# A change to a kernel

A Trainium2 kernel in Tile for eight cores. Each change is traced through the code before it is run; then its result is given, and at the end why.

## The inputs

From the reference program:

~~~python
D_MODEL = 1024
BATCH = 1
SEQ = 512
DEPTH = 2
D_FF = 2816
N_EVEN = (DEPTH + 1) // 2
N_ODD = DEPTH // 2
S5_WIDTH = D_MODEL // 2
S5_GROUP = 16
S5_GROUPS = S5_WIDTH // S5_GROUP
S5_STATE = 64
GLA_HEADS = 4
GLA_DK = D_MODEL // 4 // GLA_HEADS
GLA_DV = D_MODEL // 2 // GLA_HEADS
GLA_RANK = 16
GLA_GATE_NORM = 16.0
RET_HEADS = 8
RET_DK = D_MODEL // RET_HEADS
RET_DV = 2 * D_MODEL // RET_HEADS
ROPE_BASE = 10000.0
CHUNK = 64
EPS = 1e-6
AB_IN = S5_WIDTH + 2 * GLA_HEADS * GLA_DK + 2 * GLA_HEADS * GLA_DV + 2 * GLA_RANK
AB_OUT = S5_WIDTH + GLA_HEADS * GLA_DV
RET_IN = 2 * RET_HEADS * RET_DK + 2 * RET_HEADS * RET_DV
RET_OUT = RET_HEADS * RET_DV
kernel_name = 'hybrid_s5_gla_retention_macaron_encoder'
_first_inputs = setup_float32
_narrow_inputs = setup_float32
~~~

The reference program's inputs, by name, type and shape, before any split over the cores:

~~~text
x: bfloat16 [1, 512, 1024]
ffn1_norm: bfloat16 [2, 1024]
ffn1_w1: bfloat16 [2, 1024, 5632]
ffn1_w2: bfloat16 [2, 2816, 1024]
mix_norm: bfloat16 [2, 1024]
ffn2_norm: bfloat16 [2, 1024]
ffn2_w1: bfloat16 [2, 1024, 5632]
ffn2_w2: bfloat16 [2, 2816, 1024]
ab_w_in: bfloat16 [1, 1024, 2080]
s5_lambda_re: bfloat16 [1, 2, 32, 64]
s5_lambda_im: bfloat16 [1, 2, 32, 64]
s5_b_re: bfloat16 [1, 2, 32, 64, 16]
s5_b_im: bfloat16 [1, 2, 32, 64, 16]
s5_c_re: bfloat16 [1, 2, 32, 16, 64]
s5_c_im: bfloat16 [1, 2, 32, 16, 64]
s5_log_dt: bfloat16 [1, 2, 32]
s5_d: bfloat16 [1, 512]
s5_w_glu: bfloat16 [1, 512, 512]
gla_w_gk: bfloat16 [1, 2, 16, 256]
gla_b_gk: bfloat16 [1, 2, 256]
gla_norm: bfloat16 [1, 512]
ab_w_out: bfloat16 [1, 1024, 1024]
ret_w_in: bfloat16 [1, 1024, 6144]
ret_norm: bfloat16 [1, 2048]
ret_w_out: bfloat16 [1, 2048, 1024]
final_norm: bfloat16 [1024]
~~~

## The kernel

This version passes the check below. Parts that the changes do not touch are left out, as marked.

~~~python
import math
import numpy as np
import ml_dtypes
from concourse import mybir
import concourse.bass as bass
BF = mybir.dt.bfloat16
F32 = mybir.dt.float32
I32 = mybir.dt.int32
ACT = mybir.ActivationFunctionType
OP = mybir.AluOpType
GROUPS = [list(range(8))]
EPS = 1e-6
MAGIC = 12582912.0
TWO_PI = 6.283185
DFF = 352
PUMP = 360
_dbg = None
def input_shard_spec():
    r = ("core_a", "core_b", "hbm")
    return {
        "ffn1_w2": (None, r, None), "ffn2_w2": (None, r, None),
        "s5_lambda_re": (None, None, r, None), "s5_lambda_im": (None, None, r, None),
        "s5_b_re": (None, None, r, None, None), "s5_b_im": (None, None, r, None, None),
        "s5_c_re": (None, None, r, None, None), "s5_c_im": (None, None, r, None, None),
        "s5_log_dt": (None, None, r), "s5_d": (None, r),
        "gla_norm": (None, r), "ret_norm": (None, r), "ret_w_out": (None, r, None),
    }
def _tables():
# ... lines 29 to 37 left out
    zout = np.zeros((128, 8, 112))
# ... lines 39 to 49 left out
    kk = np.tile(np.concatenate([np.arange(9), 8 * np.arange(64)])[None], (128, 1))
# ... lines 51 to 66 left out
def kernel(tc, ins, outs):
    nc = tc.nc
    pid = nc.partition_id()
    V, S, T = nc.vector, nc.scalar, nc.tensor
    tabs = {k: nc.inline_tensor(v, name="tab_" + k) for k, v in _tables().items()}
    out = outs[0]
    with tc.sbuf_pool(name="cst", bufs=1) as cst, tc.sbuf_pool(name="wk", bufs=2) as wk, \
# ... lines 74 to 76 left out
        def P(shape, dt=F32):
            return pmm.tile(shape, dt, name="mm")
        def Q(shape, dt=F32):
            return psm.tile(shape, dt, name="sm")
        def ld(dst, src, eng=None):
            (eng or nc.sync).dma_start(out=dst, in_=src)
        xin = cst.tile([64, 1024], BF, name="xin")
        for hf in range(2):
            ld(xin[hf * 32:(hf + 1) * 32, :], ins["x"][0, bass.ds(pid * 32 + hf * 256, 32), :])
        ident = cst.tile([128, 128], BF, name="ident")
        ld(ident[:], tabs["ident"][:, :], S)
        grow = cst.tile([56, 128], BF, name="grow")
# ... lines 89 to 92 left out
        ldt = cst.tile([128, 2, 2], BF, name="ldt")
# ... lines 94 to 97 left out
        for nm in ("s5_lambda_re", "s5_lambda_im"):
            r = cst.tile([128, 2, 2], BF, name=nm)
# ... lines 100 to 102 left out
        pieces = []
        def later(dst, src):
            n = 2
            for d in dst.shape:
                n *= d
            pieces.append((dst, src, n))
        def pump(kb, gate=None):
            left = kb * 1024
            while pieces and left > 0:
                dst, src, n = pieces.pop(0)
                dma = nc.sync.dma_start(out=dst, in_=src)
                if gate is not None:
                    tc.add_manual_dep(dma.ins, gate.ins.name,
                                      mybir.DependencyInfo(mybir.DependencyClass.Sync, mybir.DependencyReason.DATA),
                                      reason="pace loads")
                left -= n
        def load_to(t, gate):
            nm = t[:].tensor.name
            last = max([i for i, p in enumerate(pieces) if p[0].tensor.name == nm], default=-1)
            for _ in range(last + 1):
                pump(1, gate)
        def need(*tiles):
            names = {t.tensor.name if hasattr(t, "tensor") else t[:].tensor.name for t in tiles}
            while any(p[0].tensor.name in names for p in pieces):
                pump(1)
        def tile_ffn(i):
            return (cst.tile([128, 8, 704], BF, name="w1_%d" % i, tag="w1", bufs=2),
                    cst.tile([128, 3, 1024], BF, name="w2_%d" % i, tag="w2", bufs=2))
        def load_ffn(i, w1, w2, l, step=4):
            a, b = tile_ffn(i)
            for k in range(0, 8, step):
                for h in range(2):
                    later(a[:, k:k + step, h * DFF:(h + 1) * DFF],
                          w1[l, k * 128:(k + step) * 128, bass.ds(pid * DFF + h * 2816, DFF)].rearrange("(k p) f -> p k f", p=128))
            for k in range(2):
                later(b[:, k, :], w2[l, k * 128:k * 128 + 128, :])
            later(b[0:96, 2, :], w2[l, 256:352, :])
            return a, b
        ffw = [load_ffn(0, ins["ffn1_w1"], ins["ffn1_w2"], 0, 8)]
# ... lines 142 to 144 left out
        def const(nm, shape, dt):
            r = cst.tile(shape, dt, name="c_" + nm)
            later(r[:], tabs[nm][:, :].rearrange("p (a b) -> p a b", a=shape[1]) if len(shape) == 3 else tabs[nm][:, :])
            return r
        kk = cst.tile([128, 73], F32, name="c_kk")
        ld(kk[:], tabs["kk"][:, :], nc.gpsimd)
        bmat = []
        for nm in ("s5_b_re", "s5_b_im"):
            r = cst.tile([128, 2, 2, 16], BF, name=nm)
# ... lines 154 to 157 left out
        for nm in ("s5_c_re", "s5_c_im"):
            r = cst.tile([16, 2, 4, 64], BF, name=nm)
# ... lines 160 to 162 left out
        dsk = cst.tile([16, 4], BF, name="dsk")
# ... lines 164 to 166 left out
        pieces.extend(rest)
        h0 = pid // 2
        win = ins["ab_w_in"]
        wa = cst.tile([128, 8, 416], BF, name="wa")
        for c0, n, off in ((0, 64, pid * 64), (64, 32, 2048), (96, 64, pid * 64 + 1536), (160, 64, h0 * 64 + 512),
                           (224, 64, h0 * 64 + 768), (288, 64, pid * 64 + 1024), (352, 64, h0 * 256 - pid * 64 + 1088)):
            src = win[0, :, off:off + n] if isinstance(off, int) else win[0, :, bass.ds(off, n)]
            later(wa[:, :, c0:c0 + n], src.rearrange("(k p) f -> p k f", p=128))
        wgk = cst.tile([128, 128], BF, name="wgk")
        nc.gpsimd.memset(wgk[:], 0.0)
        bgk = cst.tile([128, 1], BF, name="bgk")
        for d in range(2):
            later(wgk[64 + 16 * d:80 + 16 * d, d * 64:(d + 1) * 64], ins["gla_w_gk"][0, d, :, bass.ds(h0 * 64, 64)])
            later(bgk[d * 64:(d + 1) * 64, :], ins["gla_b_gk"][0, d, bass.ds(h0 * 64, 64)].unsqueeze(1))
        gnr = cst.tile([64, 1], BF, name="gnr")
        later(gnr[:], ins["gla_norm"][0, :].unsqueeze(1))
        zout = const("zout", [128, 8, 112], BF)
        masks = const("masks", [128, 2, 128], BF)
        scan0 = const("scan0", [128, 512], F32)
        wglu = cst.tile([128, 8, 512], BF, name="wglu", tag="bigB")
        wab = cst.tile([128, 8, 1024], BF, name="wab", tag="bigA")
# ... lines 188 to 197 left out
        dec = cst.tile([128, 4, 512], BF, name="dec")
        later(dec[:], tabs["decay"][bass.ds(pid * 128, 128), :].rearrange("p (a b) -> p a b", a=4))
        rnr = cst.tile([128, 2], BF, name="rnr")
        later(rnr[:], ins["ret_norm"][0, :].rearrange("(k p) -> p k", p=128))
        ffw.append(load_ffn(2, ins["ffn1_w1"], ins["ffn1_w2"], 1, 4))
        wr = cst.tile([128, 8, 768], BF, name="wr", tag="bigA")
        for c0, n, off in ((0, 128, pid * 128), (128, 128, pid * 128 + 1024), (256, 256, pid * 256 + 2048),
                           (512, 256, pid * 256 + 4096)):
            later(wr[:, :, c0:c0 + n], ins["ret_w_in"][0, :, bass.ds(off, n)].rearrange("(k p) f -> p k f", p=128))
        wro = cst.tile([128, 2, 1024], BF, name="wro", tag="bigB")
# ... lines 208 to 210 left out
        ones = cst.tile([128, 128], BF, name="ones")
        V.memset(ones[:], 1.0 / 1024)
        xT = cst.tile([128, 2, 8, 32], F32, name="xT")
# ... lines 214 to 216 left out
        for hf in range(2):
# ... lines 218 to 220 left out
        gain = cst.tile([128, 56], F32, name="gain")
        V.tensor_copy(gain[:], gps[:])
        eps = cst.tile([128, 1], F32, name="eps")
        V.memset(eps[:], EPS)
        one11 = cst.tile([1, 1], F32, name="one11")
        V.memset(one11[:], 1.0)
        def rsqrt(E, dst, src, scale, tag):
            sh = list(dst.shape)
            m = wk.tile(sh, F32, name="rq_m" + tag)
            y = wk.tile(sh, F32, name="rq_y" + tag)
            t = wk.tile(sh, F32, name="rq_t" + tag)
            V.tensor_scalar(m[:], src, scale, EPS, OP.mult, OP.add)
            E.tensor_scalar(y[:].bitcast(I32), m[:].bitcast(I32), -0.5, 1595932665.0, OP.mult, OP.add)
            for a, b, d in ((-0.703952253, 1.6819141, y[:]), (-0.5, 1.5, dst)):
                E.tensor_tensor(t[:], y[:], y[:], OP.mult)
                if E is V:
                    E.scalar_tensor_tensor(t[:], t[:], a, m[:], OP.mult, OP.mult)
                    E.scalar_tensor_tensor(d, t[:], b, y[:], OP.add, OP.mult)
                else:
                    E.tensor_tensor(t[:], t[:], m[:], OP.mult)
                    E.tensor_scalar(t[:], t[:], a, b, OP.mult, OP.add)
                    E.tensor_tensor(d, t[:], y[:], OP.mult)
        r_own = [cst.tile([128, 32], F32, name="r_own%d" % hf) for hf in range(2)]
        def bcast(dst, src, stream, before=None, **kw):
            with tc.collective(replica_groups=GROUPS, shared_outs=[dst], sems=1, stream=stream) as cc:
                if before:
                    before()
                (r,) = cc.sems
                inc = cc.remote_dma_broadcast_einops(dst, src, remote_sem=r, **kw)
                cc.wait_inc(r, inc, acquire=[dst])
        dbg = (lambda i: _dbg("x%d" % i, xT[:].rearrange("p h c t -> p h (c t)"))) if _dbg else (lambda i: None)
        def chain(hf, gi, update, E=nc.gpsimd):
            h = wk.tile([128, 8, 32], BF, name="hn%d" % hf, bufs=1)
            ev = wk.tile([128, 8, 8, 32], BF, name="ev%d" % hf, bufs=1)
            rg = wk.tile([128, 8, 32], F32, name="rg%d" % hf, bufs=1)
            evs[hf], rgs[hf] = ev, rg
            sq = wk.tile([128, 256], BF, name="sq")
            def before():
                update()
                if hf == 1 and gi:
                    dbg({2: 0, 4: 1, 1: 2, 3: 3, 5: 4}[gi])
                V.tensor_tensor(h[:], xT[:, hf], gain[:, gi * 8:gi * 8 + 8].unsqueeze(2).to_broadcast([128, 8, 32]), OP.mult)
                S.activation(sq[:], xT[:, hf].rearrange("p c t -> p (c t)"), ACT.Square)
            bcast(ev[:], h[:], "AB"[hf], before, repeat="R p c t -> S p c R t")
            yield
            ms = Q([128, 32])
            for c in range(8):
                T.matmul(ms[:], ones[:], sq[:, c * 32:(c + 1) * 32], start=c == 0, stop=c == 7)
            def stats():
                rsqrt(E, r_own[hf][:], ms[:], 1.0, "n")
            bcast(rg[:], r_own[hf][:], "rA" if hf == 0 else "rB", stats, repeat="R p t -> S p R t")
            yield
        evs, rgs = [None, None], [None, None]
        rrow = lambda hf: rgs[hf][:].rearrange("p r t -> p (r t)")
        def scatter(hf, part):
            ss = wk.tile([128, 256], BF, name="ss%d" % hf, bufs=1)
            with tc.collective(replica_groups=GROUPS, shared_outs=[ss[:]], shared_ins=[part], sems=1, stream="AB"[hf]) as cc:
                (r,) = cc.sems
                inc = cc.remote_dma_broadcast_einops(ss[:], part, remote_sem=r, reduce="R p S f -> S p f", op=OP.add)
                cc.wait_inc(r, inc, acquire=[ss[:]], acquire_for_writing=[part])
            return ss
        def project_out(hf, w, kts, rhs, evac):
            part = wk.tile([128, 8, 8, 32], BF, name="part%d" % hf, bufs=1)
            last = len(kts) - 1
            pss = {}
            def mm(mp, u, kt):
                if mp not in pss:
                    pss[mp] = P([128, 2, 256])
                m = mp * 2 + u
                T.matmul(pss[mp][:, u, :], w[0:kts[kt], kt, m * 128:(m + 1) * 128], rhs[0:kts[kt], kt, :],
                         start=kt == 0, stop=kt == last)
# ... lines 292 to 304 left out
        sss = [None, None]
        def ffn(hf, w, hook=None):
            w1, w2 = w
            need(w1)
            ev, rr = evs[hf], rrow(hf)
            hid = wk.tile([128, 3, 256], BF, name="hid%d" % hf, bufs=1)
            for mt, mn in enumerate((128, 128, 96)):
                ps = P([128, 2, 256])
                for u in range(2):
                    if hook and u:
                        hook(-1 - mt, g)
                    for c in range(8):
                        g = T.matmul(ps[0:mn, u, :], w1[:, c, u * DFF + mt * 128:u * DFF + mt * 128 + mn],
                                 ev[:, c, :, :], start=c == 0, stop=c == 7)
                tg = wk.tile([128, 256], F32, name="tg")
                V.tensor_tensor(tg[0:mn], ps[0:mn, 0, :], rr[0:mn], OP.mult)
                sg = wk.tile([128, 256], F32, name="sg")
                fill(2)
                S.activation(sg[0:mn], tg[0:mn], ACT.Silu)
                g = V.tensor_tensor(hid[0:mn, mt, :], sg[0:mn], ps[0:mn, 1, :], OP.mult)
                if hook:
                    hook(mt, g)
                fill(4)
                yield
            need(w2)
            def evac(mp, dst, src):
                for u in range(2):
                    if mp % 2 and u and fl[0] is None:
                        V.tensor_copy(dst[:, u], src[:, u])
                    else:
                        S.activation(dst[:, u], src[:, u], ACT.Copy)
                fill(3)
            yield from project_out(hf, w2, (128, 128, 96), hid, evac)
        def upd_ffn(hf):
            def f():
                t = wk.tile([128, 8, 32], F32, name="xupd")
                ss = sss[hf][:].rearrange("p (c t) -> p c t", t=32)
                V.scalar_tensor_tensor(t[:], ss, 0.5, r_own[hf][:].unsqueeze(1).to_broadcast([128, 8, 32]), OP.mult, OP.mult)
                V.tensor_tensor(xT[:, hf], xT[:, hf], t[:], OP.add)
            return f
        def upd_ret(hf):
            def f():
                V.tensor_tensor(xT[:, hf], xT[:, hf], sss[hf][:].rearrange("p (c t) -> p c t", t=32), OP.add)
            return f
        fl = [None]
        def fill(n):
            while fl[0] is not None and n > 0:
                n -= 1
                if next(fl[0], 0) == 0:
                    fl[0] = None
        def run(g, *others):
            n = 0
            for _ in g:
                for k, o in others:
                    if n >= k:
                        next(o, None)
                n += 1
        def drain(*gs):
            for g in gs:
                for _ in g:
                    pass
        pt = {}
        def s5_prepare():
            f = lambda nm, shape, dt=F32: one.tile(shape, dt, name='s5_' + nm)
# ... lines 369 to 395 left out
            rr = one.tile([128, 4], F32, name='s5_fr0')
# ... lines 397 to 400 left out
            ph = one.tile([128, 4, 73], F32, name='s5_ph', tag='s5_ph')
            V.tensor_tensor(ph[:], u[:].unsqueeze(2).to_broadcast([128, 4, 73]), kk[:].unsqueeze(1).to_broadcast([128, 4, 73]), OP.mult)
            yield
            fs = one.tile([128, 2, 4, 73], F32, name='s5_fs', tag='s5_fs')
            rr = one.tile([128, 4, 73], F32, name='s5_fr1', tag='s5_fr')
# ... lines 406 to 411 left out
            rr = one.tile([128, 4, 73], F32, name='s5_fr2', tag='s5_fr')
# ... lines 413 to 490 left out
            wv = one.tile([128, 4, 2, 8, 16], BF, name='s5_wv', tag='s5_wv')
# ... lines 492 to 515 left out
            WV = f('WV', [128, 4, 2, 128], BF)
# ... lines 517 to 532 left out
            CA = f('CA', [128, 4, 2, 9, 16], BF)
# ... lines 534 to 589 left out
            TG = f('TG', [128, 4, 128], BF)
# ... lines 591 to 596 left out
            SN = f('SN', [128, 2, 4, 64])
# ... lines 598 to 611 left out
        def s5_core(us, snd):
# ... lines 613 to 617 left out
            U = one.tile([128, 4, 64], BF, name="U")
# ... lines 619 to 630 left out
            f = lambda nm, shape, dt=F32: one.tile(shape, dt, name="s5c_" + nm)
            a = one.tile([128, 2, 4, 64], F32, name="s5c_a", tag="s5_wv")
            b = one.tile([128, 2, 4, 64], F32, name="s5c_b", tag="s5_ph")
            cb = pt["C"].unsqueeze(1).to_broadcast([128, 2, 4, 64])
            for q in range(2):
                V.tensor_tensor(a[:, q], vp[:, q], pt["C"], OP.mult)
                V.tensor_tensor(b[:, q], vp[:, 1 - q], pt["SN"][:, q], OP.mult)
            V.tensor_tensor(a[:], a[:], b[:], OP.add)
            yield
            z = one.tile([128, 2, 4, 64], F32, name="s5c_z", tag="s5_fs")
            fl = lambda t: t[:].rearrange("p a b c -> p (a b c)")
            V.tensor_tensor_scan(fl(z), fl(pt["rho"]), fl(a), 0.0, OP.mult, OP.add)
            yield
            for q in range(2):
                V.tensor_tensor(a[:, q], z[:, q], pt["C"], OP.mult)
                V.tensor_tensor(b[:, q], z[:, 1 - q], pt["SN"][:, q], OP.mult)
            xs = pt["xs"]
            for q in range(2):
                V.tensor_tensor(xs[:, q, :, 1:65], a[:, q], b[:, q], OP.subtract)
            yield
            Y = one.tile([128, 4, 64], BF, name="Y")
            for g2 in range(2):
                rows = slice(g2 * 64, g2 * 64 + 64)
                yp = P([128, 2, 64])
                for gp in range(2):
                    g = gp * 2 + g2
                    T.matmul(yp[:, gp, :], pt["TG"][:, g, :], U[:, g, :], start=True, stop=False)
                    for d in range(2):
                        dg = d * 2 + gp
# ... lines 660 to 667 left out
            for s in range(8):
                for g in range(4):
                    T.matmul(yt[64:128, :].rearrange("p (c s) -> p s c", s=8)[:, s, :], zout[:, s, 48 - 16 * g:112 - 16 * g],
                             Y[:, g, :], start=g == 0, stop=g == 3)
            for hf in range(2):
                S.activation(snd[64:128, :, hf, :], yt[64:128, hf * 256:(hf + 1) * 256].rearrange("p (s t) -> p s t", s=8),
                             ACT.Gelu_apprx_tanh)
        def ab_proj(hf, o, ops):
            ev, rr = evs[hf], rrow(hf)
            cs_ = slice(hf * 256, hf * 256 + 256)
            t_ps = P([128, 2, 256])
            for u, (c0, n) in enumerate(((0, 96), (96, 64))):
                for c in range(8):
                    T.matmul(t_ps[0:n, u, :], wa[:, c, c0:c0 + n], ev[:, c, :, :], start=c == 0, stop=c == 7)
            qk_ps = P([128, 256])
            for c in range(8):
                T.matmul(qk_ps[:], wa[:, c, 160:288], ev[:, c, :, :], start=c == 0, stop=c == 7)
            v_ps = P([128, 2, 128])
            for u in range(2):
                for c in range(8):
                    T.matmul(v_ps[:, u, :], ev[:, c, u * 4:u * 4 + 4, :].rearrange("p r t -> p (r t)"), wa[:, c, 288:416],
                             start=c == 0, stop=c == 7)
            yield
            g = V.tensor_tensor(o["us"][:, cs_], t_ps[0:96, 0, :], rr[0:96], OP.mult)
            if hf:
                load_to(ffw[1][1], g)
            ogs = one.tile([64, 256], F32, name="ogs%d" % hf)
            V.tensor_tensor(ogs[:], t_ps[0:64, 1, :], rr[0:64], OP.mult)
            S.activation(o["sog"][:, cs_], ogs[:], ACT.Silu)
            z_ps = P([128, 256])
            T.matmul(z_ps[:], wgk[64:96, :], o["us"][64:96, cs_], start=True, stop=True)
            rt_ps = Q([128, 2])
            for u in range(2):
                T.matmul(rt_ps[:, u:u + 1], rr[0:1, u * 128:(u + 1) * 128], one11[:], start=True, stop=True)
            rt = one.tile([128, 2], F32, name="rt%d" % hf)
            V.tensor_copy(rt[:], rt_ps[:])
            qk = one.tile([128, 2, 256], F32, name="qk%d" % hf, tag="qk%d" % hf)
            for u in range(2):
                for d in range(2):
                    V.tensor_tensor(qk[d * 64:d * 64 + 64, u, :], qk_ps[u * 64:u * 64 + 64, :], rr[u * 64:u * 64 + 64], OP.mult)
            for u in range(2):
                V.tensor_scalar(o["v"][:, hf * 2 + u, :], v_ps[:, u, :], rt[:, u:u + 1], None, OP.mult)
            for u in range(2):
                r = slice(u * 64, u * 64 + 64)
                V.tensor_copy(o["vz"][r, u, hf * 2:hf * 2 + 2, :], o["v"][r, hf * 2:hf * 2 + 2, :])
            ops["z"], ops["qk"] = z_ps, qk
            yield
        def ab_half(hf, o, ops):
            cs_ = slice(hf * 256, hf * 256 + 256)
            z_ps, qk = ops["z"], ops["qk"]
            sp = one.tile([128, 256], F32, name="sp", tag="sp")
            rl = one.tile([128, 256], F32, name="rl")
            S.preload_act_table_set("natural_log_exp_and_others")
            S.activation(sp[:], z_ps[:], ACT.Abs, bias=o["bgk"][:])
            S.activation(rl[:], z_ps[:], ACT.Relu, bias=o["nbg"][:], scale=-1.0)
            S.activation(sp[:], sp[:], ACT.Exp, scale=-1.0)
            S.activation(sp[:], sp[:], ACT.Ln, bias=1.0)
            V.tensor_tensor(sp[:], sp[:], rl[:], OP.add)
            Pc = one.tile([128, 256], F32, name="Pc%d" % hf)
            V.tensor_tensor_scan(Pc[0:64, :], scan0[0:64, 0:256], sp[0:64, :], 0.0, OP.mult, OP.add)
            V.tensor_tensor_scan(Pc[64:128, ::-1], scan0[64:128, 255::-1], sp[64:128, ::-1], 0.0, OP.mult, OP.add)
            yield
            E = one.tile([128, 2, 256], F32, name="E%d" % hf, tag="E%d" % hf)
            S.activation(E[:, 1, :], Pc[:], ACT.Exp, scale=1.0 / 16)
            S.activation(E[:, 0, :], Pc[:], ACT.Exp, scale=-1.0 / 16)
            V.tensor_tensor(o["ki"][:, cs_], qk[:, 1, :], E[:, 1, :], OP.mult)
            for d in range(2):
                r = slice(d * 64, d * 64 + 64)
                V.scalar_tensor_tensor(o["qd"][r, d, cs_], qk[r, 0, :], 0.125, E[r, 0, :], OP.mult, OP.mult)
            dc = o["dc"]
            S.activation(dc[0:64, hf * 4:hf * 4 + 4], Pc[0:64, 63::64], ACT.Exp, scale=-1.0 / 16)
            S.activation(dc[64:128, 4 - hf * 4:8 - hf * 4], Pc[64:128, 192::-64], ACT.Exp, scale=-1.0 / 16)
            yield
            kt_ps = P([128, 2, 128], BF)
            for u in range(2):
                T.transpose(kt_ps[:, u, :], o["ki"][:, hf * 256 + u * 128:hf * 256 + (u + 1) * 128], ident[:])
            kit = one.tile([128, 2, 128], BF, name="kit%d" % hf)
            S.activation(kit[:], kt_ps[:], ACT.Copy)
            s_ps = P([128, 2, 2, 128])
            for u in range(2):
                us_ = slice(hf * 256 + u * 128, hf * 256 + (u + 1) * 128)
                for d in range(2):
                    T.matmul(s_ps[:, d, u, :], o["ki"][:, us_], o["qd"][:, d, us_], start=True, stop=True)
            g = V.tensor_tensor(o["sm"][:, hf], s_ps[:], masks[:].unsqueeze(2).to_broadcast([128, 2, 2, 128]), OP.mult)
            yield
            for c in range(hf * 4, hf * 4 + 4):
                u = (c // 2) % 2
                for d in range(2):
                    n = c if d == 0 else 7 - c
                    T.matmul(o["kv"][n // 4][d * 64:d * 64 + 64, n % 4, :], kit[:, u, d * 64:d * 64 + 64],
                             o["vz"][:, c % 2, c // 2, :], start=True, stop=True)
            yield
        def ab_state(o, snd):
            U = one.tile([128, 8, 128], F32, name="Ust", tag="Ust")
            Tb = one.tile([128, 8, 128], BF, name="Tb", tag="Tb")
            o_ps = P([128, 512])
            for tt in range(4):
                for d in range(2):
                    T.matmul(o_ps[:, tt * 128:(tt + 1) * 128], o["v"][:, tt, :], o["sm"][:, tt // 2, d, tt % 2, :],
                             start=tt == 0 and d == 0, stop=False, skip_group_check=True)
            for n in range(7):
                kv = o["kv"][n // 4][:, n % 4, :]
                if n == 0:
                    V.tensor_copy(U[:, 0, :], kv)
                else:
                    V.scalar_tensor_tensor(U[:, n, :], U[:, n - 1, :], o["dc"][:, n - 1:n], kv, OP.mult, OP.add)
                S.activation(Tb[:, n + 1, :], U[:, n, :], ACT.Copy, scale=o["dc"][:, n:n + 1])
                if n % 2:
                    yield
            for c in (3, 4, 2, 5, 1, 6, 0, 7):
                q_ = slice(c * 64, c * 64 + 64)
                for d in range(2):
                    n = c if d == 0 else 7 - c
                    if n:
                        T.matmul(o_ps[:, q_], Tb[:, n, :], o["qd"][:, d, q_], start=False, stop=d == 1 or c == 7, skip_group_check=True)
            yield
            sq = one.tile([128, 512], BF, name="gsq", tag="sp")
            S.activation(sq[:], o_ps[:], ACT.Square)
            gg = one.tile([64, 512], F32, name="gg", tag="qk1")
            V.scalar_tensor_tensor(gg[:], o_ps[0:64, :], o["gn"][:], o["sog"][:], OP.mult, OP.mult)
            m_ps = P([128, 512])
            T.matmul(m_ps[:], ones[:], sq[:], start=True, stop=True)
            ln = one.tile([64, 512], F32, name="gln", tag="E0")
            S.activation(ln[:], m_ps[0:64, :], ACT.Ln, scale=8.0, bias=eps[0:64])
            S.activation(ln[:], ln[:], ACT.Exp, scale=-0.5)
            yield
            for hf in range(2):
                cs_ = slice(hf * 256, hf * 256 + 256)
                V.tensor_tensor(snd[0:64, :, hf, :], gg[:, cs_].rearrange("p (s t) -> p s t", t=32),
                                ln[:, cs_].rearrange("p (s t) -> p s t", t=32), OP.mult)
            yield
        def ab_consts():
            need(wa, wgk, bgk, gnr, zout, masks, scan0)
            o = {
                "us": one.tile([96, 512], BF, name="us"), "sog": one.tile([64, 512], F32, name="sog"),
                "v": one.tile([128, 4, 128], BF, name="v_sb"), "ki": one.tile([128, 512], BF, name="ki"),
                "qd": one.tile([128, 2, 512], BF, name="qd"), "vz": one.tile([128, 2, 4, 128], BF, name="vz"), "dc": one.tile([128, 8], F32, name="dc"),
                "sm": one.tile([128, 2, 2, 2, 128], BF, name="sm"),
            }
            nc.gpsimd.memset(o["qd"][:], 0.0)
            nc.gpsimd.memset(o["vz"][:], 0.0)
            for nm, src, n, k in (("bgk", bgk, 128, 1.0), ("nbg", bgk, 128, -1.0), ("gn", gnr, 64, 1.0)):
                o[nm] = one.tile([n, 1], F32, name="c_" + nm)
                nc.gpsimd.tensor_scalar(o[nm][:], src[:], k, None, OP.mult)
            return o
        def mixer_ab(pend):
            o = ab_consts()
            A, B = {}, {}
            snd = one.tile([128, 8, 2, 32], BF, name="snd")
            g = ab_proj(0, o, A)
            next(g)
            drain(g)
            drain(pend)
            gA = ab_half(0, o, A)
            next(gA)
            fill(1000)
            g = ab_proj(1, o, B)
            next(g)
            next(gA)
            drain(g)
            gS = s5_core(o["us"][0:64, :], snd)
            next(gS)
            o["kv"] = [P([128, 4, 128]) for _ in range(2)]
            next(gA)
            gB = ab_half(1, o, B)
            next(gB)
            next(gS)
            drain(gA)
            next(gB)
            next(gS)
            next(gB)
            next(gS)
            drain(gB)
            run(ab_state(o, snd), (0, gS))
            drain(gS)
            rcv = one.tile([128, 8, 64], BF, name="rcv")
            bcast(rcv[:], snd[:].rearrange("p s h t -> p s (h t)"), "A", rearrange="R p S f -> S p R f")
            need(wglu, wab)
            gl_ps = P([128, 8, 64])
            for rp in range(8):
                for r in range(8):
                    T.matmul(gl_ps[64:128, rp, :], wglu[64:128, r, rp * 64:(rp + 1) * 64], rcv[64:128, r, :],
                             start=r == 0, stop=r == 7)
            th = one.tile([128, 8, 64], F32, name="gth", tag="qk0")
            S.activation(th[64:128], gl_ps[64:128], ACT.Tanh, scale=0.5)
            rc2 = one.tile([128, 8, 64], BF, name="rc2")
            V.tensor_scalar(rc2[0:64], rcv[0:64], 2.0, None, OP.mult)
            V.scalar_tensor_tensor(rc2[64:128], th[64:128], 1.0, rcv[64:128], OP.add, OP.mult)
            xo = P([128, 8, 64])
            for m in range(8):
                for r in range(8):
                    T.matmul(xo[:, m, :], wab[:, r, m * 128:(m + 1) * 128], rc2[:, r, :], start=r == 0, stop=r == 7)
            def upd(hf):
                return lambda: V.scalar_tensor_tensor(xT[:, hf], xo[:, :, hf * 32:(hf + 1) * 32], 0.5, xT[:, hf], OP.mult, OP.add)
            return upd
        def mixer_ret(pend):
            need(wr, wro, cosT, sinT, dec, rnr)
            qk = one.tile([128, 2, 512], BF, name="qkr", tag="Tb")
            v_sb = one.tile([128, 4, 256], BF, name="rv", tag="E0")
            sog = one.tile([128, 2, 2, 256], BF, name="rsog", tag="E1")
            stb = one.tile([128, 4, 512], BF, name="rst", tag="Ust")
            rn = one.tile([128, 2], F32, name="rn")
            nc.gpsimd.tensor_copy(rn[:], rnr[:])
            def proj(hf):
# ... lines 872 to 882 left out
                cr = one.tile([128, 2, 256], F32, name="csr", tag="s5_wv")
                V.tensor_tensor(cr[:, 0, :], cosT[:, cs_], rr, OP.mult)
                V.tensor_tensor(cr[:, 1, :], sinT[:, cs_], rr, OP.mult)
                a = one.tile([128, 2, 256], F32, name="rota", tag="s5_ph")
                b = one.tile([128, 2, 256], F32, name="rotb", tag="s5_fs")
# ... lines 888 to 897 left out
                rt = wk.tile([128, 2], F32, name="rrt")
                V.tensor_copy(rt[:], rt_ps[:])
                tg = one.tile([128, 2, 256], F32, name="rtg", tag="qk0")
# ... lines 901 to 911 left out
            def scores(jt, i0, i1):
                sps = P([128, i1 - i0])
                T.matmul(sps[:], qk[:, 1, jt * 128:(jt + 1) * 128], qk[:, 0, i0:i1], start=True, stop=True)
                V.tensor_tensor(stb[:, jt, i0:i1], sps[:], dec[:, jt, i0:i1], OP.mult)
# ... lines 916 to 925 left out
            def out(hf):
# ... lines 927 to 933 left out
                sq = wk.tile([128, 2, 256], BF, name="rsq", bufs=1)
                S.activation(sq[:], ops[:], ACT.Square)
                oT = wk.tile([128, 2, 256], BF, name="roT", bufs=1)
# ... lines 937 to 942 left out
                rr = wk.tile([128, 256], F32, name="rrr", bufs=1)
                S.activation(rr[:], ms[:], ACT.Ln, scale=4.0, bias=eps[:])
                S.activation(rr[:], rr[:], ACT.Exp, scale=-0.5)
                def evac(mp, dst, src):
                    for u in range(2):
                        V.tensor_tensor(dst[:, u], src[:, u], rr[:].rearrange("p (s t) -> p s t", t=32), OP.mult)
# ... lines 949 to 953 left out
            drain(oA)
            cA = chain(0, 5, upd_ret(0))
            drain(oB)
            drain(cA)
        AT = 2
        def chains(gi, upd):
            for hf in range(2):
                c = chain(hf, gi, upd(hf))
                next(c)
                yield c
        prep = s5_prepare()
        c0, c1 = chain(0, 0, lambda: None, V), chain(1, 0, lambda: None, V)
        next(c0)
        next(c1)
        drain(c0, c1)
        fl[0] = prep
        fill(24)
        def hook00(mt, g):
            if mt == -1:
                load_to(wa, g)
        def spread(mt, g):
            if mt == 0:
                pump(260, g)
        def hook10(mt, g):
            if mt == 0:
                load_to(rnr, g)
        hooks = {(0, 0): hook00, (1, 0): hook10}
        for k in ((1, 1), (2, 0), (2, 1)):
            hooks[k] = spread
        def pair(i, gi, pend=None, extra=None):
            o = [(0, extra)] if extra else []
            run(ffn(0, ffw[i], hooks.get((i, 0))), *([(AT, pend)] if pend else []), *o)
            if pend:
                drain(pend)
            if gi is None:
                return
            cA = chain(0, gi, upd_ffn(0))
            run(ffn(1, ffw[i], hooks.get((i, 1))), (AT, cA), *o)
            drain(cA)
            return chain(1, gi, upd_ffn(1))
        pend = pair(0, 2)
        upd = mixer_ab(pend)
        cs = [chain(hf, 4, upd(hf), V) for hf in range(2)]
        next(cs[0])
        next(cs[1])
        drain(*cs)
        pend = pair(1, 1)
        pend = pair(2, 3, pend)
        mixer_ret(pend)
        pend = chain(1, 5, upd_ret(1))
        def final(hf):
            upd_ffn(hf)()
            sq = wk.tile([128, 256], BF, name="sq")
            S.activation(sq[:], xT[:, hf].rearrange("p c t -> p (c t)"), ACT.Square)
            h = wk.tile([128, 8, 32], BF, name="hn%d" % hf, bufs=1)
# ... lines 1009 to 1015 left out
            r = wk.tile([32, 1], F32, name="rfin")
            rsqrt(V, r[:], ms[:], 1.0, "f")
            fs = wk.tile([32, 1024], BF, name="fs", bufs=1)
            V.tensor_scalar(fs[:], fp[:], r[:], None, OP.mult)
            fin = wk.tile([32, 8, 1024], BF, name="fin", bufs=1)
# ... lines 1021 to 1029 left out
~~~

## The check

Each version is built for the chip and then run in the instruction-level simulator with its race detector on. The run must end, and the outputs must be finite and agree with the reference within bounds. A version can fail by a data race, a semaphore race, a deadlock, NaN or inf, wrong values, a read of memory that it has not written, or a refusal by the build. The simulator fills memory that was never written with NaN and refuses most reads of bytes that still belong to an earlier tile. Tile gives a tile its slot at its first write; tiles of one tag take their slots in the order in which the code first writes them, while other ready work may be reordered; a deadlock over slots is found when the kernel is built.

## Change 1, to the kernel above

~~~diff
--- before.py
+++ after.py
@@ -167,9 +167,9 @@
         pieces.extend(rest)
         h0 = pid // 2
         win = ins["ab_w_in"]
-        wa = cst.tile([128, 8, 416], BF, name="wa")
+        wa = cst.tile([128, 8, 544], BF, name="wa")
         for c0, n, off in ((0, 64, pid * 64), (64, 32, 2048), (96, 64, pid * 64 + 1536), (160, 64, h0 * 64 + 512),
-                           (224, 64, h0 * 64 + 768), (288, 64, pid * 64 + 1024), (352, 64, h0 * 256 - pid * 64 + 1088)):
+                           (288, 64, h0 * 64 + 768), (416, 64, pid * 64 + 1024), (480, 64, h0 * 256 - pid * 64 + 1088)):
             src = win[0, :, off:off + n] if isinstance(off, int) else win[0, :, bass.ds(off, n)]
             later(wa[:, :, c0:c0 + n], src.rearrange("(k p) f -> p k f", p=128))
         wgk = cst.tile([128, 128], BF, name="wgk")
@@ -249,6 +249,27 @@
                 inc = cc.remote_dma_broadcast_einops(dst, src, remote_sem=r, **kw)
                 cc.wait_inc(r, inc, acquire=[dst])
         dbg = (lambda i: _dbg("x%d" % i, xT[:].rearrange("p h c t -> p h (c t)"))) if _dbg else (lambda i: None)
+        def nchain(hf, gi, update, E=V):
+            h = wk.tile([128, 8, 32], BF, name="hn%d" % hf, bufs=1)
+            ev = wk.tile([128, 8, 8, 32], BF, name="ev%d" % hf, bufs=1)
+            evs[hf], rgs[hf] = ev, None
+            sq = wk.tile([128, 256], BF, name="sq")
+            xg = wk.tile([128, 8, 32], F32, name="xupd")
+            update()
+            if hf == 1 and gi:
+                dbg({2: 0, 4: 1, 1: 2, 3: 3, 5: 4}[gi])
+            S.activation(sq[:], xT[:, hf].rearrange("p c t -> p (c t)"), ACT.Square)
+            V.tensor_tensor(xg[:], xT[:, hf], gain[:, gi * 8:gi * 8 + 8].unsqueeze(2).to_broadcast([128, 8, 32]), OP.mult)
+            yield
+            ms = Q([128, 32])
+            for c in range(8):
+                T.matmul(ms[:], ones[:], sq[:, c * 32:(c + 1) * 32], start=c == 0, stop=c == 7)
+            def stats():
+                r = wk.tile([128, 32], F32, name="rn_r")
+                rsqrt(E, r[:], ms[:], 1.0, "n")
+                V.tensor_tensor(h[:], xg[:], r[:].unsqueeze(1).to_broadcast([128, 8, 32]), OP.mult)
+            bcast(ev[:], h[:], "AB"[hf], stats, repeat="R p c t -> S p c R t")
+            yield
         def chain(hf, gi, update, E=nc.gpsimd):
             h = wk.tile([128, 8, 32], BF, name="hn%d" % hf, bufs=1)
             ev = wk.tile([128, 8, 8, 32], BF, name="ev%d" % hf, bufs=1)
@@ -271,7 +292,7 @@
             bcast(rg[:], r_own[hf][:], "rA" if hf == 0 else "rB", stats, repeat="R p t -> S p R t")
             yield
         evs, rgs = [None, None], [None, None]
-        rrow = lambda hf: rgs[hf][:].rearrange("p r t -> p (r t)")
+        rrow = lambda hf: rgs[hf][:].rearrange("p r t -> p (r t)") if rgs[hf] is not None else None
         def scatter(hf, part):
             ss = wk.tile([128, 256], BF, name="ss%d" % hf, bufs=1)
             with tc.collective(replica_groups=GROUPS, shared_outs=[ss[:]], shared_ins=[part], sems=1, stream="AB"[hf]) as cc:
@@ -316,8 +337,11 @@
                     for c in range(8):
                         g = T.matmul(ps[0:mn, u, :], w1[:, c, u * DFF + mt * 128:u * DFF + mt * 128 + mn],
                                  ev[:, c, :, :], start=c == 0, stop=c == 7)
-                tg = wk.tile([128, 256], F32, name="tg")
-                V.tensor_tensor(tg[0:mn], ps[0:mn, 0, :], rr[0:mn], OP.mult)
+                tg = ps[:, 0, :]
+                if rr is not None:
+                    tgt = wk.tile([128, 256], F32, name="tg")
+                    V.tensor_tensor(tgt[0:mn], tg[0:mn], rr[0:mn], OP.mult)
+                    tg = tgt[:]
                 sg = wk.tile([128, 256], F32, name="sg")
                 fill(2)
                 S.activation(sg[0:mn], tg[0:mn], ACT.Silu)
@@ -341,6 +365,11 @@
                 ss = sss[hf][:].rearrange("p (c t) -> p c t", t=32)
                 V.scalar_tensor_tensor(t[:], ss, 0.5, r_own[hf][:].unsqueeze(1).to_broadcast([128, 8, 32]), OP.mult, OP.mult)
                 V.tensor_tensor(xT[:, hf], xT[:, hf], t[:], OP.add)
+            return f
+        def upd_half(hf):
+            def f():
+                xv = xT[:, hf].rearrange("p c t -> p (c t)")
+                V.scalar_tensor_tensor(xv, sss[hf][:], 0.5, xv, OP.mult, OP.add)
             return f
         def upd_ret(hf):
             def f():
@@ -643,7 +672,7 @@
             yield
             for q in range(2):
                 V.tensor_tensor(a[:, q], z[:, q], pt["C"], OP.mult)
-                V.tensor_tensor(b[:, q], z[:, 1 - q], pt["SN"][:, q], OP.mult)
+                nc.gpsimd.tensor_tensor(b[:, q], z[:, 1 - q], pt["SN"][:, q], OP.mult)
             xs = pt["xs"]
             for q in range(2):
                 V.tensor_tensor(xs[:, q, :, 1:65], a[:, q], b[:, q], OP.subtract)
@@ -673,48 +702,39 @@
                 S.activation(snd[64:128, :, hf, :], yt[64:128, hf * 256:(hf + 1) * 256].rearrange("p (s t) -> p s t", s=8),
                              ACT.Gelu_apprx_tanh)
         def ab_proj(hf, o, ops):
-            ev, rr = evs[hf], rrow(hf)
+            ev = evs[hf]
             cs_ = slice(hf * 256, hf * 256 + 256)
+            def mm(dst, c0, n):
+                for c in range(8):
+                    T.matmul(dst, wa[:, c, c0:c0 + n], ev[:, c, :, :], start=c == 0, stop=c == 7)
             t_ps = P([128, 2, 256])
-            for u, (c0, n) in enumerate(((0, 96), (96, 64))):
-                for c in range(8):
-                    T.matmul(t_ps[0:n, u, :], wa[:, c, c0:c0 + n], ev[:, c, :, :], start=c == 0, stop=c == 7)
-            qk_ps = P([128, 256])
-            for c in range(8):
-                T.matmul(qk_ps[:], wa[:, c, 160:288], ev[:, c, :, :], start=c == 0, stop=c == 7)
+            mm(t_ps[0:96, 0, :], 0, 96)
+            g = V.tensor_copy(o["us"][:, cs_], t_ps[0:96, 0, :])
+            if hf:
+                load_to(ffw[1][1], g)
+            mm(t_ps[0:64, 1, :], 96, 64)
+            S.activation(o["sog"][:, cs_], t_ps[0:64, 1, :], ACT.Silu)
+            z_ps = P([128, 256])
+            ops["z"] = z_ps
+            T.matmul(z_ps[:], wgk[64:96, :], o["us"][64:96, cs_], start=True, stop=True)
+            yield
+            qk = P([128, 2, 256])
+            mm(qk[:, 0, :], 160, 128)
+            mm(qk[:, 1, :], 288, 128)
             v_ps = P([128, 2, 128])
             for u in range(2):
                 for c in range(8):
-                    T.matmul(v_ps[:, u, :], ev[:, c, u * 4:u * 4 + 4, :].rearrange("p r t -> p (r t)"), wa[:, c, 288:416],
+                    T.matmul(v_ps[:, u, :], ev[:, c, u * 4:u * 4 + 4, :].rearrange("p r t -> p (r t)"), wa[:, c, 416:544],
                              start=c == 0, stop=c == 7)
-            yield
-            g = V.tensor_tensor(o["us"][:, cs_], t_ps[0:96, 0, :], rr[0:96], OP.mult)
-            if hf:
-                load_to(ffw[1][1], g)
-            ogs = one.tile([64, 256], F32, name="ogs%d" % hf)
-            V.tensor_tensor(ogs[:], t_ps[0:64, 1, :], rr[0:64], OP.mult)
-            S.activation(o["sog"][:, cs_], ogs[:], ACT.Silu)
-            z_ps = P([128, 256])
-            T.matmul(z_ps[:], wgk[64:96, :], o["us"][64:96, cs_], start=True, stop=True)
-            rt_ps = Q([128, 2])
-            for u in range(2):
-                T.matmul(rt_ps[:, u:u + 1], rr[0:1, u * 128:(u + 1) * 128], one11[:], start=True, stop=True)
-            rt = one.tile([128, 2], F32, name="rt%d" % hf)
-            V.tensor_copy(rt[:], rt_ps[:])
-            qk = one.tile([128, 2, 256], F32, name="qk%d" % hf, tag="qk%d" % hf)
-            for u in range(2):
-                for d in range(2):
-                    V.tensor_tensor(qk[d * 64:d * 64 + 64, u, :], qk_ps[u * 64:u * 64 + 64, :], rr[u * 64:u * 64 + 64], OP.mult)
-            for u in range(2):
-                V.tensor_scalar(o["v"][:, hf * 2 + u, :], v_ps[:, u, :], rt[:, u:u + 1], None, OP.mult)
+            V.tensor_copy(o["v"][:, hf * 2:hf * 2 + 2, :], v_ps[:])
             for u in range(2):
                 r = slice(u * 64, u * 64 + 64)
-                V.tensor_copy(o["vz"][r, u, hf * 2:hf * 2 + 2, :], o["v"][r, hf * 2:hf * 2 + 2, :])
-            ops["z"], ops["qk"] = z_ps, qk
+                nc.gpsimd.tensor_copy(o["vz"][r, u, hf * 2:hf * 2 + 2, :], o["v"][r, hf * 2:hf * 2 + 2, :])
+            ops["qk"] = qk
             yield
         def ab_half(hf, o, ops):
             cs_ = slice(hf * 256, hf * 256 + 256)
-            z_ps, qk = ops["z"], ops["qk"]
+            z_ps = ops["z"]
             sp = one.tile([128, 256], F32, name="sp", tag="sp")
             rl = one.tile([128, 256], F32, name="rl")
             S.preload_act_table_set("natural_log_exp_and_others")
@@ -727,6 +747,7 @@
             V.tensor_tensor_scan(Pc[0:64, :], scan0[0:64, 0:256], sp[0:64, :], 0.0, OP.mult, OP.add)
             V.tensor_tensor_scan(Pc[64:128, ::-1], scan0[64:128, 255::-1], sp[64:128, ::-1], 0.0, OP.mult, OP.add)
             yield
+            qk = ops["qk"]
             E = one.tile([128, 2, 256], F32, name="E%d" % hf, tag="E%d" % hf)
             S.activation(E[:, 1, :], Pc[:], ACT.Exp, scale=1.0 / 16)
             S.activation(E[:, 0, :], Pc[:], ACT.Exp, scale=-1.0 / 16)
@@ -757,6 +778,10 @@
                     T.matmul(o["kv"][n // 4][d * 64:d * 64 + 64, n % 4, :], kit[:, u, d * 64:d * 64 + 64],
                              o["vz"][:, c % 2, c // 2, :], start=True, stop=True)
             yield
+        def warm(n):
+            w = Q([128, 512])
+            for _ in range(n):
+                T.matmul(w[:], ident[:], wa[:, 0, 0:512], start=True, stop=True)
         def ab_state(o, snd):
             U = one.tile([128, 8, 128], F32, name="Ust", tag="Ust")
             Tb = one.tile([128, 8, 128], BF, name="Tb", tag="Tb")
@@ -797,7 +822,6 @@
                                 ln[:, cs_].rearrange("p (s t) -> p s t", t=32), OP.mult)
             yield
         def ab_consts():
-            need(wa, wgk, bgk, gnr, zout, masks, scan0)
             o = {
                 "us": one.tile([96, 512], BF, name="us"), "sog": one.tile([64, 512], F32, name="sog"),
                 "v": one.tile([128, 4, 128], BF, name="v_sb"), "ki": one.tile([128, 512], BF, name="ki"),
@@ -806,57 +830,73 @@
             }
             nc.gpsimd.memset(o["qd"][:], 0.0)
             nc.gpsimd.memset(o["vz"][:], 0.0)
+            for c0 in (160, 288):
+                nc.gpsimd.tensor_copy(wa[:, :, c0 + 64:c0 + 128], wa[:, :, c0:c0 + 64])
             for nm, src, n, k in (("bgk", bgk, 128, 1.0), ("nbg", bgk, 128, -1.0), ("gn", gnr, 64, 1.0)):
                 o[nm] = one.tile([n, 1], F32, name="c_" + nm)
                 nc.gpsimd.tensor_scalar(o[nm][:], src[:], k, None, OP.mult)
             return o
-        def mixer_ab(pend):
-            o = ab_consts()
+        def mixer_ab(o, pend):
+            need(wa, wgk, bgk, gnr, zout, masks, scan0)
             A, B = {}, {}
             snd = one.tile([128, 8, 2, 32], BF, name="snd")
-            g = ab_proj(0, o, A)
-            next(g)
-            drain(g)
+            pA, pB = ab_proj(0, o, A), ab_proj(1, o, B)
+            next(pA)
+            fill(6)
+            next(pend)
+            gA = ab_half(0, o, A)
+            next(pA)
+            fill(4)
+            next(pend)
             drain(pend)
-            gA = ab_half(0, o, A)
             next(gA)
-            fill(1000)
-            g = ab_proj(1, o, B)
-            next(g)
+            fill(6)
             next(gA)
-            drain(g)
-            gS = s5_core(o["us"][0:64, :], snd)
-            next(gS)
             o["kv"] = [P([128, 4, 128]) for _ in range(2)]
             next(gA)
+            fill(8)
+            drain(gA)
+            fill(1000)
             gB = ab_half(1, o, B)
+            gS = s5_core(o["us"][0:64, :], snd)
+            next(pB)
+            next(gS)
             next(gB)
+            next(pB)
             next(gS)
-            drain(gA)
             next(gB)
             next(gS)
             next(gB)
             next(gS)
             drain(gB)
-            run(ab_state(o, snd), (0, gS))
+            gT = ab_state(o, snd)
+            next(gT)
+            next(gS)
+            next(gT)
+            next(gT)
+            drain(gT)
             drain(gS)
             rcv = one.tile([128, 8, 64], BF, name="rcv")
             bcast(rcv[:], snd[:].rearrange("p s h t -> p s (h t)"), "A", rearrange="R p S f -> S p R f")
             need(wglu, wab)
-            gl_ps = P([128, 8, 64])
-            for rp in range(8):
-                for r in range(8):
-                    T.matmul(gl_ps[64:128, rp, :], wglu[64:128, r, rp * 64:(rp + 1) * 64], rcv[64:128, r, :],
-                             start=r == 0, stop=r == 7)
-            th = one.tile([128, 8, 64], F32, name="gth", tag="qk0")
-            S.activation(th[64:128], gl_ps[64:128], ACT.Tanh, scale=0.5)
+            warm(14)
+            gl_ps, xo = P([128, 8, 64]), P([128, 8, 64])
+            th = one.tile([128, 8, 64], F32, name="gth")
             rc2 = one.tile([128, 8, 64], BF, name="rc2")
             V.tensor_scalar(rc2[0:64], rcv[0:64], 2.0, None, OP.mult)
-            V.scalar_tensor_tensor(rc2[64:128], th[64:128], 1.0, rcv[64:128], OP.add, OP.mult)
-            xo = P([128, 8, 64])
-            for m in range(8):
-                for r in range(8):
-                    T.matmul(xo[:, m, :], wab[:, r, m * 128:(m + 1) * 128], rc2[:, r, :], start=r == 0, stop=r == 7)
+            for q in range(2):
+                rs_ = slice(q * 4, q * 4 + 4)
+                for rp in range(q * 4, q * 4 + 4):
+                    for r in range(8):
+                        T.matmul(gl_ps[64:128, rp, :], wglu[64:128, r, rp * 64:(rp + 1) * 64], rcv[64:128, r, :],
+                                 start=r == 0, stop=r == 7)
+                S.activation(th[64:128, rs_], gl_ps[64:128, rs_], ACT.Tanh, scale=0.5)
+                V.scalar_tensor_tensor(rc2[64:128, rs_], th[64:128, rs_], 1.0, rcv[64:128, rs_], OP.add, OP.mult)
+            for q in range(2):
+                for m in range(8):
+                    for r in range(q * 4, q * 4 + 4):
+                        T.matmul(xo[:, m, :], wab[:, r, m * 128:(m + 1) * 128], rc2[:, r, :],
+                                 start=q == 0 and m == 0 and r == 0, stop=r == 7, skip_group_check=True)
             def upd(hf):
                 return lambda: V.scalar_tensor_tensor(xT[:, hf], xo[:, :, hf * 32:(hf + 1) * 32], 0.5, xT[:, hf], OP.mult, OP.add)
             return upd
@@ -962,12 +1002,13 @@
                 next(c)
                 yield c
         prep = s5_prepare()
-        c0, c1 = chain(0, 0, lambda: None, V), chain(1, 0, lambda: None, V)
+        c0, c1 = nchain(0, 0, lambda: None), nchain(1, 0, lambda: None)
         next(c0)
         next(c1)
         drain(c0, c1)
         fl[0] = prep
         fill(24)
+        o_ab = ab_consts()
         def hook00(mt, g):
             if mt == -1:
                 load_to(wa, g)
@@ -980,19 +1021,18 @@
         hooks = {(0, 0): hook00, (1, 0): hook10}
         for k in ((1, 1), (2, 0), (2, 1)):
             hooks[k] = spread
-        def pair(i, gi, pend=None, extra=None):
-            o = [(0, extra)] if extra else []
-            run(ffn(0, ffw[i], hooks.get((i, 0))), *([(AT, pend)] if pend else []), *o)
+        def pair(i, gi, pend=None, chain=chain, upd=upd_ffn):
+            run(ffn(0, ffw[i], hooks.get((i, 0))), *([(AT, pend)] if pend else []))
             if pend:
                 drain(pend)
             if gi is None:
                 return
-            cA = chain(0, gi, upd_ffn(0))
-            run(ffn(1, ffw[i], hooks.get((i, 1))), (AT, cA), *o)
+            cA = chain(0, gi, upd(0))
+            run(ffn(1, ffw[i], hooks.get((i, 1))), (AT, cA))
             drain(cA)
-            return chain(1, gi, upd_ffn(1))
-        pend = pair(0, 2)
-        upd = mixer_ab(pend)
+            return chain(1, gi, upd(1))
+        pend = pair(0, 2, None, nchain, upd_half)
+        upd = mixer_ab(o_ab, pend)
         cs = [chain(hf, 4, upd(hf), V) for hf in range(2)]
         next(cs[0])
         next(cs[1])
~~~

### Trace

1. The diff, in order.
 - `wa` grows from 416 to 544 columns. The k pieces move to 288 and the v pieces to 416 and 480.
 - `nchain` is new: tags `hn`, `ev`, `sq`, `xupd`, `rn_r`, one Q bank, streams A/B. It sets `rgs[hf]` to None.
 - `rrow` may return None. In `ffn`, `tg` may be the PSUM view itself.
 - `upd_half` is new.
 - In `s5_core` the second `b` product goes to GpSimd.
 - `ab_proj` is rewritten: PSUM `qk`, no `rr`, a GpSimd copy to `vz`.
 - `ab_half` reads `ops["qk"]` after its first yield.
 - `warm` is new.
 - `ab_consts` loses its `need(...)` and gains two in-tile copies of `wa`.
 - `mixer_ab` is reordered, takes `o`, and starts with the `need`. `gl_ps`/`xo` are split in halves.
 - The driver uses `nchain` for the first norms, calls `ab_consts()` after `fill(24)`, and gives `pair` new parameters.

2. Column map of `wa`. DMA pieces cover 0:64, 64:96, 96:160, 160:224, 288:352, 416:480 and 480:544. The copies `wa[:, :, c0 + 64:c0 + 128]` cover 224:288 and 352:416. Together that is 0:544 without a gap. The readers use 0:96, 96:160, 160:288, 288:416, 416:544, and `warm` uses 0:512. The layout itself is consistent. Growth is 128*8*2 = 2048 bytes per partition, with `qk0/1` float tiles, `ogs` and `rt` removed from the mixer, so no sum is needed.

3. `nchain` data. h = x * gain * r is sent already normalised, so gate and up need no `rr`. `ev` is written by the broadcast and acquired through `wait_inc`. `r` is written by `rsqrt` before the multiply. With E = V, `rsqrt` reads PSUM `ms` only in `V.tensor_scalar`. `upd_half` adds 0.5*ss, which matches dropping `r_own` from `upd_ffn`. Later pairs use `chain` and `upd_ffn`; the gi=4 chains write `r_own` before `pair(1, 1)` reads it. This closes.

4. `ffn` with `rr` None: `S.activation(sg[0:mn], tg[0:mn], ACT.Silu)` reads PSUM on ScalarE, which is legal, and the VectorE multiply then has one PSUM input (`ps[0:mn, 1, :]`) and one SBUF input. The Trainium skill's PSUM page allows at most one PSUM tensor input on VectorE, and this keeps to it.

5. Engine legality elsewhere. `nc.gpsimd.tensor_tensor(b[:, q], z..., SN...)` has only SBUF operands. The `vz` copy reads `o["v"]` in SBUF. In `ab_half`, `qk[:, 1, :]` is PSUM and `E` is SBUF, so again one PSUM input. The GpSimd copies of `wa` and of `bgk` are SBUF to SBUF. All are legal; who wrote their sources is a separate question.

6. Generator order in `mixer_ab`. The first `next(pA)` writes `us` for half 0 and `z`; the second writes `qk` and `v`. `next(gA)` reads `ops["z"]`, which is set. `pB` is created early but its body starts only at `next(pB)`, after `pend` has set `evs[1]`. `next(gS)` follows the first `next(pB)`, so `us` has both halves. The second `next(gB)` takes `ops["qk"]` after the second `next(pB)`. Names exist in time.

7. The accumulation in `xo`. One bank: 8*64 floats = 2048 bytes. `start` holds only for q=0, m=0, r=0. By the skill's PSUM page that clears the written-bits of the whole bank over the written quadrants; m=1, r=0 finds clear bits and overwrites; q=1, m=0, r=4 finds set bits and adds. Eight terms per m result. `gl_ps` starts each rp group at r=0, and columns of finished groups are never added to again. Both close.

8. The sources in `ab_consts`. Does anything load them before the call? The `wa` pieces are queued, not issued: `later(...)` does only `pieces.append((dst, src, n))`. For queued pieces a DMA is created only in `pump`. Before the change, the first line of `ab_consts` was `need(wa, wgk, bgk, gnr, zout, masks, scan0)`, which pumps until those names leave the list. That line now sits at the head of `mixer_ab`.

9. The driver in order: `nchain` twice, `fl[0] = prep`, `fill(24)`, `o_ab = ab_consts()`, then the hook definitions, then `pair(0, 2, None, nchain, upd_half)`, then `mixer_ab`. The printed pumps for `wa` are `hook00`, which does `load_to(wa, g)` with mt == -1 inside `ffn(0, ...)`, and the `need` in `mixer_ab`. Both come after `ab_consts`. `nchain` has no pump.

10. Could `fill(24)` have drained the queue that far? The list has `rest` restored by `pieces.extend(rest)` before the `wa` pieces, and `ffn` itself still begins with `need(w1)`. Parts of `s5_prepare` and lines 142 to 144 are left out, so a pump there cannot be excluded from print. What prints is that `hook00` waits until a matmul of the first `ffn` to issue `wa`, which would find nothing to do if `wa` were already issued. `bgk` and `gnr` lie even further back in the list.

11. Trips of the new loop under the printed order. c0=160: GpSimd reads `wa[:, :, 160:224]`, 64 columns by 8, with no writer yet, and writes 224:288. c0=288: reads 288:352, again no writer, and writes 352:416. Then `tensor_scalar(o["bgk"], bgk)` reads a tile with no DMA behind it, and likewise `nbg` from `bgk` and `gn` from `gnr`. Can the dependency tracker make these wait for the later DMA? It orders a read after writes already traced; a DMA traced afterwards is placed behind the read as write-after-read. The copy therefore reads bytes nobody wrote, and the later load does not refresh 224:288 or 352:416.

12. Effect: the first read meets never-written memory, before any matmul uses the duplicated columns. NaN in q, k and the gate bias would only be a later consequence.

13. Weighing. PSUM slot counts for the P pool are not printed, so a slot deadlock from the reordered `kv`, `qk` and `z` tiles stays possible but unshown. The early reads of `wa`, `bgk` and `gnr` hold on every schedule the printed lines allow, and they come earliest. The forecast is a read of unwritten memory; the remaining doubt is an unseen pump in the omitted lines.

Verdict before the run: it reads memory that it has not written, or goes out of bounds (chance of passing: 7 in 100).

### Result

The version read memory that it had not written, or went out of bounds.

~~~text
concourse.bass_interp.WorkerFailure: Worker process crashed during simulation: 1 (exit code 1), 3 (exit code 1), 4 (exit code 1), 5 (exit code 1), 6 (exit code 1), 7 (exit code 1), 8 (exit code 1)
Worker 1 raised RuntimeError: Attempt to read data for sbuf tensor wa_158 (id: 21) accessed memory that's uninitialized
(The other workers' errors are in this exception's `raised`, and on stderr.)
~~~

## Trying a fix

Steps 8 and 11 found this: sbuf tensor `wa_158` in worker 1's message is `wa`, read in `ab_consts`. The reads of `bgk` and `gnr` there share the slip. All need loads traced first; moving them behind `need` in `mixer_ab` keeps the early memsets and `hook00`'s pacing.

~~~diff
--- before.py
+++ after.py
@@ -831,4 +831,7 @@
             nc.gpsimd.memset(o["qd"][:], 0.0)
             nc.gpsimd.memset(o["vz"][:], 0.0)
+            return o
+        def mixer_ab(o, pend):
+            need(wa, wgk, bgk, gnr, zout, masks, scan0)
             for c0 in (160, 288):
                 nc.gpsimd.tensor_copy(wa[:, :, c0 + 64:c0 + 128], wa[:, :, c0:c0 + 64])
@@ -836,7 +839,4 @@
                 o[nm] = one.tile([n, 1], F32, name="c_" + nm)
                 nc.gpsimd.tensor_scalar(o[nm][:], src[:], k, None, OP.mult)
-            return o
-        def mixer_ab(o, pend):
-            need(wa, wgk, bgk, gnr, zout, masks, scan0)
             A, B = {}, {}
             snd = one.tile([128, 8, 2, 32], BF, name="snd")
~~~

Every DMA into `wa`, `bgk` and `gnr` is now traced before GpSimd reads it, and the copies precede the first `next(pA)`, so each matmul waits for the duplicated columns. No tile is added. The failing version already reached simulation, so space and slots held there. The main remaining risk is a fault hidden further on, in the reordered mixer or the single-broadcast norm. Chance of passing: 77 in 100.

The patched version passed the check.

The patched version passed, so nothing that the failed read hid fails the check; it was not run on a chip. The patch cures the fault and keeps the early memsets. It gives up tracing the `wa` copies and the `bgk` and `gnr` scaling ahead of the first `ffn`. Putting the `need` back at the head of `ab_consts` would be another place to mend. No run tested the move of the `bgk` and `gnr` reads alone.

## Why change 1 failed

The rule is that dependencies are drawn from the accesses already traced, so a read traced before its load does not wait for it. Before the change, the `need` at the head of `ab_consts` protected the reads of `bgk` and `gnr`; the copies inside `wa` are new with the change, and nothing loads their source before them. A chip would be harmed: columns 224:288 and 352:416 would keep stale bytes that the q and k matmuls read (not run on a chip).

The trace in hindsight. The forecast was right, by the true cause. Steps 8 to 11 decided it. Step 5 passed the `wa` copies on engine legality only and left their writers open, which was sound. Step 10 left open a pump in left-out lines; the message settles that none had loaded all of `wa`. Step 13 left a slot deadlock open; such a deadlock is found at the build, and the failing version reached the simulator. The patched version keeps its generator order in `mixer_ab` and passes. One step is false, without bearing on the result: step 2 counts the `qk0/1` tiles as space regained, but `rtg` and `gg` still use the tags `qk0` and `qk1` at 2048 bytes per partition each, and `gth` loses its tag and takes 2048 bytes of its own. A sum was therefore needed; that the failing version reached the simulator shows that it fits.

To carry over. When loads are queued in a list and issued by a later call, check for each moved or hoisted reader that the issuing call for its tile is traced before it, above all where the change also moves that call.
